# A change to a kernel

A Trainium2 kernel in raw Bass. Each change is traced through the code before it is run; then its result is given, and at the end why.

## The inputs

From the reference program:

~~~python
D_MODEL = 1024
BATCH = 1
SEQ = 256
DEPTH = 1
N_BRANCH = 4
BRANCH_W = D_MODEL // 2
DN_HEADS = 4
DN_DK = BRANCH_W // DN_HEADS
DN_DV = BRANCH_W // DN_HEADS
DN_CHUNK = 64
CONV_W = 4
GM_GROUPS = 4
GM_CH = BRANCH_W // GM_GROUPS
GM_CHUNK = 128
SW_HEADS = 8
SW_KV_HEADS = 2
SW_HD = BRANCH_W // SW_HEADS
SW_WINDOW = 128
SW_BLOCK = 128
MEM_LEN = 256
XM_HEADS = 4
XM_HD = BRANCH_W // XM_HEADS
EPS = 1e-6
NEG_INF = -1e30
IN_SPLITS = [
    3 * BRANCH_W,
    BRANCH_W,
    DN_HEADS,
    DN_HEADS,
    2 * BRANCH_W,
    BRANCH_W,
    SW_HEADS * SW_HD,
    SW_KV_HEADS * SW_HD,
    SW_KV_HEADS * SW_HD,
    BRANCH_W,
    XM_HEADS * XM_HD,
    BRANCH_W,
    N_BRANCH * D_MODEL,
]
D_IN = sum(IN_SPLITS)
DEPTH_2 = 2
N_MIXERS = 2
RMS_EPS = 1e-6
FFN_HIDDEN = 2816
Q_BLOCK = 128
NEG = -1e30
MLA_HEADS = 16
MLA_Q_LORA = 384
MLA_KV_LORA = 256
MLA_NOPE = 64
MLA_ROPE = 32
MLA_V = 64
ROPE_THETA = 10000.0
NSA_HEADS = 16
NSA_GROUPS = 4
NSA_QK = 64
NSA_V = 64
def setup_inputs(seed=0):
    out = dict(first_inputs(seed))
    for name, value in second_inputs(seed + 1).items():
        if name != "x":
            out[name + "_2"] = value
    return out
def setup_inputs(seed=0):
    import zlib
    import numpy as np
    out = dict(_drawn_inputs(seed))
    spreads = {}
    factors = {'norm_mem': 5.956,
     'sinks': 6.086,
     'ffn_norm_a_2': 8.0,
     'mix_norm_2': 8.0,
     'ffn_norm_b_2': 8.0,
     'final_norm_2': 32.648,
     'mla_q_norm_2': 8.0,
     'mla_kv_norm_2': 8.0,
     'nsa_cmp_pos_k_2': 22.44,
     'nsa_cmp_pos_v_2': 30.912,
     'rel_bias_2': 4.884}
    for name, (base, spread) in spreads.items():
        noise = np.random.default_rng([zlib.crc32(name.encode()), seed]).standard_normal(out[name].shape)
        drawn = base * np.exp(spread * noise) if base else spread * noise
        out[name] = __import__('jax').numpy.asarray(drawn.astype(out[name].dtype))
    for name, factor in factors.items():
        out[name] = (out[name] * factor).astype(out[name].dtype)
    return out
~~~

## The kernel

This version passes the check below. Parts that the changes do not touch are left out, as marked.

~~~python
import numpy as np
from contextlib import ExitStack
import concourse.bass as bass
from concourse import mybir
F32 = mybir.dt.float32
F32R = mybir.dt.float32r
ALU = mybir.AluOpType
ACT = mybir.ActivationFunctionType
AX = mybir.AxisListType
P = 128
S = 256
TT = S // P
D = 1024
KC = D // P
# ... lines 15 to 17 left out
EPS = 1e-6
# ... lines 19 to 63 left out
GATE_AND_UP = {f"f{f}{part}{i}" for f in range(4) for part in "gu" for i in range(FT)}
# ... lines 65 to 122 left out
def lay_out(a):
# ... lines 124 to 126 left out
    def narrow(w, c0, n):
        return cols(np.concatenate([w[:, c0:c0 + n], np.zeros((D, P - n), np.float32)], axis=1), 0, P)
# ... lines 129 to 156 left out
    for n in range(NBR):
        for h in range(2):
            for g in range(2):
                put(f"gate{n}{h}{g}", cols(w_in[512 * g:512 * g + 512], o_g + D * n + 512 * h, 512))
# ... lines 161 to 165 left out
    for f in range(4):
        ab, l = "ab"[f % 2], f // 2
        g, u, d = (a[f"ffn_{ab}_w_{x}_2"][l] for x in ("gate", "up", "down"))
        for i in range(FT):
            put(f"f{f}g{i}", cols(g, CW * i))
            put(f"f{f}u{i}", cols(u, CW * i))
            put(f"f{f}d{i}", cols(d[CW * i:CW * (i + 1)], 0, D))
# ... lines 173 to 175 left out
    last = np.concatenate([win_m[:, 512:640], np.zeros((D, 64), np.float32), rope, rope[:, 16:],
# ... lines 177 to 184 left out
    put("uk", cols(np.ascontiguousarray(kv[:, :, 0]).reshape(MLA_KVL, D), 0, D))
    put("uv", cols(np.ascontiguousarray(kv[:, :, 1]).reshape(MLA_KVL, D), 0, D))
    for n, name in enumerate(("nkc", "nvc", "nks", "nvs", "nkw", "nvw")):
        put(name, cols(win_n, D + CW * n))
# ... lines 189 to 204 left out
    tok = lambda v: v[0].reshape(TT, P, D).transpose(1, 0, 2)
# ... lines 206 to 209 left out
    arrays = {
# ... lines 211 to 213 left out
        "post": np.broadcast_to(a["norm_post"][0], (P, D)),
        "final": np.broadcast_to(a["final_norm_2"], (P, D)),
# ... lines 216 to 220 left out
def build(nc, A, out):
    ctx = ExitStack()
    with ctx:
# ... lines 224 to 230 left out
        x = sb("x", [P, TT, D])
        xs = sb("xs", [P, TT, D])
# ... lines 233 to 238 left out
        SCR = 14336
# ... lines 240 to 248 left out
        scr = sb("scr", [P, SCR])
# ... lines 250 to 286 left out
        at_buf = carve(scr, [("s", 1024), ("p", 1024)])
        at_s = [at_buf["s"][:, 0:512], at_buf["s"][:, 512:1024], xs[:, 0, 0:512]]
        at_p = [at_buf["p"][:, 512 * i:512 * i + 512] for i in range(2)]
        xm = carve(scr, [("k", 1024), ("v", 1040), ("q", 1024), ("z", 1024), ("y", 1024)], 2048)
        sw = carve(scr, [("v", 272), ("k", 1024), ("q", 2048), ("z", 1024), ("y", 1024)], 7184)
        gm = carve(scr, [("u", 1024), ("z", 1024), ("v", 1024), ("w", 512), ("wt", 512), ("sq", 1024)], 2048)
        dn = carve(scr, [("cin", 3120), ("cact", 3072), ("tok", 3072), ("kb", 1024), ("rw", 512),
                         ("kt", 1024), ("qt", 1024), ("qgt", 512), ("kd", 512)])
        mg = carve(scr, [("sg", 2048), ("prod", 2048), ("m", 2048), ("o", 2048), ("post", 1024)])
        ff = carve(scr, [("sg", 512), ("h", 512), ("g", 512), ("u", 512)])
        ml = carve(scr, [("buf", 2048), ("q", 4096), ("k", 4096), ("y", 2048), ("v1", 1040)])
# ... lines 298 to 300 left out
        mlb = carve(scr, [("sq", 1280), ("rows", 512)])
        ch_ = yth.rearrange("p n k s -> p (n k) s")[:, 4:9]
        cl_ = ytl.rearrange("p n k s -> p (n k) s")[:, 0:5]
        ns = carve(scr, [("q", 2048), ("qs", 4096), ("ks", 2048), ("bias", 4096), ("xk", 1280),
# ... lines 305 to 311 left out
        def s_(name):
            if name not in sems:
                sems[name] = ctx.enter_context(nc.semaphore(name))
            return sems[name]
        raw_here = [s_(f"raw_here{i}") for i in range(SLOTS)]
        w_high, w_low, w_used = s_("w_high"), s_("w_low"), s_("w_used")
        bank_done = [s_("bank_done0"), s_("bank_done1")]
# ... lines 319 to 362 left out
        class Chain:
            def __init__(self, eng, name):
                self.eng, self.sem, self.n = eng, s_(name), 0
# ... lines 366 to 375 left out
        TURNS = {
            "mem": (xs, 8, "mem") + NTM, "pre": (xs, 8, "pre", nth, ntl),
# ... lines 378 to 388 left out
        turned, turn_high, turn_low = s_("turned"), s_("turn_high"), s_("turn_low")
# ... lines 390 to 404 left out
        def act_turn(act, name, banks=slice(None)):
            _, _, gain, high_, _ = TURNS[name]
            for b, count, chunks in turn_banks(name)[banks]:
# ... lines 408 to 411 left out
                else:
                    for c in chunks:
                        at = 256 * (c - 2 * b)
                        last = nc.scalar.activation(high_[:, c, :], ps[b][:, at:at + 256], ACT.Copy,
                                                    scale=vcol(gain, c))
# ... lines 417 to 434 left out
        x_ready = s_("x_ready")
        UPDATES = ["post", "ffn0", "mla", "ffn1", "ffn2", "nsa", "ffn3"]
        NORM_OF = {"f0": "post", "mx0": "ffn0", "f1": "mla", "f2": "ffn1", "mx1": "ffn2", "f3": "nsa",
                   "final": "ffn3"}
        PARTS = 4
        def updated(name, part=PARTS - 1):
            return PARTS * UPDATES.index(name) + part + 1
        def by_rows(name):
            return NORM_OF[name].startswith("ffn")
        NORMS = ["mem", "pre", "post", "f0", "mx0", "f1", "f2", "mx1", "f3", "final"]
        SCALED = ["pre"]
        LATE = ["f0", "mx0", "f1", "f2", "mx1", "f3"]
        SPREAD = ["mem", "f0", "f1", "f2", "mx1", "f3"]
        norm_src = {"mem": scr[:, 0:TT * D].rearrange("p (t c) -> p t c", t=TT)}
        norm_ss = {n: tiny(TT) for n in NORMS}
        norm_ms = {n: tiny(TT) for n in NORMS}
        norm_rs = {n: tiny(TT) for n in NORMS}
        half_rs = {f"f{f}": tiny(TT) for f in range(4)}
        half_root = s_("half_root")
        power = tiny(16)
        one_col = tiny(1)
        mark_col = tiny(1)
        MEAN = D ** -0.5
        part_mean = {"post": tiny(TT * 2), "final": tiny(TT * 2)}
        squared, final_squared = s_("squared"), 4
        norm_sum, norm_root, norm_scaled = (s_(n) for n in ("norm_sum", "norm_root", "norm_scaled"))
        def act_norm(act, name, tiles=range(TT)):
            src = norm_src.get(name, x)
            for t in tiles:
# ... lines 464 to 467 left out
                if name in NORM_OF:
                    act.wait_ge(x_ready, updated(NORM_OF[name], 2 * t + 1 if name == "f0" else 2 + t))
                nc.scalar.activation(xs[:, t, :], src[:, t, :], ACT.Square,
                                     accum_out=norm_ss[name][:, t:t + 1]).then_inc(norm_sum, 1)
        def pool_norm(pool, ch, name, tiles=range(TT)):
            n = NORMS.index(name)
            for t in tiles:
                pool.wait_ge(norm_sum, TT * n + t + 1)
                ch.link(nc.gpsimd.tensor_scalar(norm_ms[name][:, t:t + 1], norm_ss[name][:, t:t + 1], 1.0 / D, EPS,
                                                ALU.mult, ALU.add))
                nc.gpsimd.tensor_tensor(norm_rs[name][:, t:t + 1], norm_ms[name][:, t:t + 1], power[:, 0:1],
                                        ALU.pow).then_inc(norm_root, 1)
        def pool_both_norms(pool, ch, name):
            n = NORMS.index(name)
            pool.wait_ge(norm_sum, TT * n + TT)
            ch.link(nc.gpsimd.tensor_scalar(norm_ms[name], norm_ss[name], 1.0 / D, EPS, ALU.mult, ALU.add))
            nc.gpsimd.tensor_tensor(norm_rs[name], norm_ms[name], power[:, 0:TT], ALU.pow).then_inc(norm_root, TT)
        def pool_first_part(pool, ch, name, t, count):
            pool.wait_ge(squared, count)
            part = part_mean[name][:, 2 * t:2 * t + 1]
            ch.mark(nc.gpsimd.tensor_scalar(part, part, 1.0, EPS, ALU.mult, ALU.add))
        def pool_last_part(pool, ch, name, t, count):
            at = TT * NORMS.index(name) + t + 1
            ch.join()
            pool.wait_ge(squared, count)
            nc.gpsimd.tensor_tensor(norm_ms[name][:, t:t + 1], part_mean[name][:, 2 * t:2 * t + 1],
                                    part_mean[name][:, 2 * t + 1:2 * t + 2], ALU.add).then_inc(norm_sum, 1)
            pool.wait_ge(norm_sum, at)
            nc.gpsimd.tensor_tensor(norm_rs[name][:, t:t + 1], norm_ms[name][:, t:t + 1], power[:, 0:1], ALU.pow)\
                .then_inc(norm_root, 1)
        def root_here(eng, name, t=TT - 1):
            eng.wait_ge(norm_root, TT * NORMS.index(name) + t + 1)
        def dve_norm(dve, name):
            src = norm_src.get(name, x)
            for t in range(TT):
                root_here(dve, name, t)
                nc.vector.tensor_scalar(xs[:, t, :], src[:, t, :], norm_rs[name][:, t:t + 1], None, ALU.mult)\
                    .then_inc(norm_scaled, 1)
        def pe_norm(pe, name):
            n = SCALED.index(name)
            for t in range(TT):
                pe.wait_ge(norm_scaled, TT * n + t + 1)
                for b, _, chunks in turn_banks(name):
                    for c in chunks:
                        at = 256 * (c - 2 * b) + P * t
                        last = nc.tensor.transpose(ps[b][:, at:at + P], xs[:, t, P * c:P * c + P], ident)
# ... lines 514 to 516 left out
        late_turned, late_high, late_low, late_spread, late_root = (
            s_("late_" + n) for n in ("turned", "high", "low", "spread", "root"))
        root_row = scr[:, SCR - 256:SCR]
# ... lines 520 to 522 left out
        def late_at(name, chunk):
            return KC * LATE.index(name) + chunk + 1
        def pair_at(name, chunk):
            return PARTS * LATE.index(name) + chunk // 2 + 1
        def pe_late_turn(pe, name, t, chunks, part):
            pe.wait_ge(x_ready, updated(NORM_OF[name], part))
# ... lines 529 to 532 left out
        def act_late_turn(act, name, chunks):
            for c in chunks:
                if c % 2 == 0:
                    act.wait_ge(late_turned, pair_at(name, c))
                ins = nc.scalar.activation(nth[:, c, :], late_bank(name, c), ACT.Copy, scale=vcol(LATE_GAIN[name], c))
# ... lines 538 to 545 left out
        def pool_late_root(pool, ch, name):
# ... lines 547 to 550 left out
            if name in half_rs:
                root_here(pool, name)
                nc.gpsimd.tensor_scalar(half_rs[name], norm_rs[name], 0.5, 1.0, ALU.mult, ALU.mult).then_inc(half_root, 1)
# ... lines 554 to 557 left out
        def pe_late_root(pe, name):
            root_here(pe, name)
            if name in LATE:
                pe.wait_ge(late_low, late_at(name, KC - 1))
            for t in range(TT):
                last = nc.tensor.transpose(root_bank(name)[:, P * t:P * t + P], across(norm_rs[name][:, t:t + 1]), ident)
            last.then_inc(late_spread, 1)
        def act_late_root(act, name):
            n = SPREAD.index(name)
            act.wait_ge(late_spread, n + 1)
            nc.scalar.activation(root_row[:, :], root_bank(name)[:, 0:S], ACT.Copy).then_inc(late_root, 1)
        def root_row_here(eng, name):
            eng.wait_ge(late_root, SPREAD.index(name) + 1)
# ... lines 571 to 610 left out
        def pe_plain(pe, name, kind, after=None, acts=NT_):
# ... lines 612 to 632 left out
        half_done = s_("half_done")
        def half_here(eng, name):
            eng.wait_ge(half_done, HALVES.index(name) + 1)
# ... lines 636 to 711 left out
        for h in range(XM_H):
            UNITS.append(dict(products=[(xm["q"][:, S * h:S * h + S], xm["k"][:, S * h:S * h + S])],
                              v=[v[:, h, :] for v in xm_v], d=P, causal=False, mask=None, scale=P ** -0.5))
        for h in range(SW_H):
            kv = h // (SW_H // SW_KV)
            UNITS.append(dict(products=[(sw_qs[:, h, :], k[:, kv, :]) for k in sw_ks],
                              v=[v[:, kv, :] for v in sw_v_], d=64, causal=True, mask=window, scale=SW_D ** -0.5))
        for h in range(MLA_H):
            UNITS.append(dict(products=[(r3(ml["q"], MLA_H)[:, h, :], r3(ml["k"], MLA_H)[:, h, :])],
                              v=[v[:, h, :] for v in ml_v_], d=64, causal=True, mask=causal, scale=None))
        for kk, vv in (("ks", "vs"), ("kw", "vw")):
            for h in range(NSA_H):
                g = h // NSA_R
                UNITS.append(dict(products=[(ns_qs[:, h, :], k[:, g, :]) for k in ns_ks[kk]],
                                  v=[v[:, g, :] for v in ns_v[vv]],
                                  d=64, causal=True, mask=r3(ns["bias"], NSA_H)[:, h, ::-1], scale=NSA_D ** -0.5))
# ... lines 728 to 731 left out
        at_scored, at_max, at_exp, at_turned, at_out, at_read = (
            s_(n) for n in ("at_scored", "at_max", "at_exp", "at_turned", "at_out", "at_read"))
        at_copied = [s_("at_copied0"), s_("at_copied1")]
        at_weighted = s_("at_weighted")
# ... lines 736 to 871 left out
        def act_units(act, first, n, lead, sinks=False, y=None, splits=(), behind={}):
            for a in range(first, first + n + 3):
# ... lines 874 to 877 left out
                if a < first + n:
# ... lines 879 to 889 left out
                    for t in (1, 0):
                        c = cols_of(u, t)
                        last = nc.scalar.activation(at_s[b][:, c], src[:, c], ACT.Exp,
                                                    scale=-1.0 if u["causal"] else u["scale"],
# ... lines 894 to 904 left out
        def dve_scores(dve, ch, a, sinks):
# ... lines 906 to 913 left out
            for t in (1, 0):
                c = cols_of(u, t)
                m = u["mask"] if t == 1 else u["mask"][:, P:2 * P]
                scale = q_negscale[:, t:t + 1] if u["scale"] is None else -u["scale"]
                most = neg_sink[:, a - SW0:a - SW0 + 1] if sinks else 3e38
                last = nc.vector.tensor_tensor_reduce(at_s[b][:, c], ps[a % 2][:, c], m, scale, most, ALU.add, ALU.min,
                                                      at_nm[r][:, t:t + 1])
            last.then_inc(at_max, 1)
        def dve_single_units(dve, ch, first, n, evac, lead, last_loads):
            for a in range(first, first + n + 4):
# ... lines 924 to 935 left out
                if a < first + n:
                    nc.vector.tensor_scalar(at_nm[a % RING], at_mx[a % RING], -UNITS[a]["scale"], None, ALU.mult)\
# ... lines 938 to 940 left out
        def dve_units(dve, ch, first, n, evac, lead, sinks=False, y=None, weigh=None, splits=()):
            for a in range(first, first + n + 5):
# ... lines 943 to 946 left out
                if ready:
# ... lines 948 to 950 left out
                    if sinks:
                        ch.mark(nc.vector.tensor_tensor(by_unit(at_sums[p % 3]), sums, by_unit(at_sinkexp[p % 3]), ALU.add))
# ... lines 953 to 976 left out
        zeroed, mixer_root = s_("zeroed"), s_("mixer_root")
        ZEROED = ["sw_k", "first_ones", "conv", "mla_ones", "xk", "xv", "vc", "cmp", "nsa_ones"]
        MIXERS = ["gm", "dn_in", "dn_out"]
        def zeroed_here(eng, name):
            eng.wait_ge(zeroed, ZEROED.index(name) + 1)
        def mixer_root_here(eng, name):
            eng.wait_ge(mixer_root, MIXERS.index(name) + 1)
        out_written = s_("out_written")
        first_here = [s_(f"first_here{b}") for b in range(3)]
        second_here = s_("second_here")
        first_high, first_low = s_("first_high"), s_("first_low")
        mem_here, ident_here, x_here, row_here = [s_("mem_here0"), s_("mem_here1")], s_("ident_here"), s_("x_here"), \
            s_("row_here")
# ... lines 990 to 995 left out
        sw_turned = s_("sw_turned")
        sw_vt = xm["q"][:, 0:S]
        gm_loaded, gm_sum, gm_vn, gm_wmask, gm_mixed, gm_y, gm_high, gm_low = (
            s_("gm_" + n) for n in ("loaded", "sum", "vn", "wmask", "mixed", "y",
# ... lines 1000 to 1018 left out
        d_kbt = xs[:, 0, :]
        d_level = xs[:, 1, 0:LEVELS * P].rearrange("p (l i) -> p l i", l=LEVELS)
# ... lines 1021 to 1025 left out
        (dn_conv, dn_act, dn_turn, dn_tok, dn_sum, dn_ready, dn_fm, dn_fa, dn_fd, dn_absz,
         dn_exps, dn_g, dn_gcs, dn_gcd, dn_egs, dn_diff, dn_ed, dn_kk, dn_la, dn_lm, dn_p, dn_pc, dn_y,
         dn_t, dn_u, dn_uc, dn_wc, dn_o0, dn_sc, dn_vnd, dn_osum, dn_out,
         dn_level, dn_tap0, dn_bas, dn_back, dn_side, dn_gcr) = (
            s_("dn_" + n) for n in ("conv", "act", "turn", "tok", "sum", "ready", "fm", "fa", "fd",
# ... lines 1031 to 1056 left out
        stack_high, stack_low = s_("stack_high"), s_("stack_low")
# ... lines 1058 to 1079 left out
        def dve_low_keys(keys, n, src, part=slice(None)):
            for (own, to, k), (_, _, high_) in list(zip(key_parts(keys[1], n), key_parts(keys[0], n)))[part]:
                last = nc.vector.tensor_tensor(k[to], src[own], high_[own].bitcast(F32), ALU.subtract)
            return last
        ff_gcross, ff_ucross, ff_gsum, ff_usum, ff_gnorm, ff_gate, ff_h, ff_hhigh, ff_hlow, ff_quarter = (
            s_("ff_" + n) for n in ("gcross", "ucross", "gsum", "usum", "gnorm", "gate", "h", "hhigh", "hlow",
# ... lines 1086 to 1093 left out
        def pe_ffn(pe, f, follow=None):
# ... lines 1095 to 1143 left out
            def down(t, c, i=None, first=False):
                weights_here(pe, t, i)
                pe.wait_ge(ff_hlow, val(c + 1, by(i, 1)))
                w = slot(t, 2, D)
# ... lines 1148 to 1155 left out
            def last_down(t, c):
                weights_here(pe, t)
                pe.wait_ge(ff_hlow, c + 1)
                w = slot(t, 2, D)
# ... lines 1160 to 1245 left out
        def dve_ffn(dve, f, follow=None, tail={}):
            tb = TILE[f"f{f}g0"]
            n0 = FT * f
            def gate_sum(c, i=None):
# ... lines 1250 to 1252 left out
                nc.vector.tensor_tensor(r3(ff["g"], 2), halves(gate_ps)[0], r3(ff["sg"], 2), ALU.add).then_inc(ff_gsum, 1)
# ... lines 1254 to 1256 left out
            def up_sum(c, i=None):
                dve.wait_ge(ff_ucross, val(c + 1, by(i, 1)))
                nc.vector.tensor_tensor(r3(ff["u"], 2), halves(up_ps)[0], r3(ff["u"], 2), ALU.add).then_inc(ff_usum, 1)
# ... lines 1260 to 1269 left out
            def update(q):
# ... lines 1271 to 1276 left out
                nc.vector.scalar_tensor_tensor(out=xo, in0=ps[2 * tt + half][:, :],
                                               scalar=half_rs[f"f{f}"][:, tt:tt + 1], in1=xo, op0=ALU.mult,
                                               op1=ALU.add).then_inc(x_ready, 1)
# ... lines 1280 to 1330 left out
        mg_sig, mg_mul, mg_add, mg_post = (s_("mg_" + n) for n in ("sig", "mul", "add", "post"))
# ... lines 1332 to 1420 left out
        def dve_merge_half(dve, n, half, turned_before=False):
# ... lines 1422 to 1429 left out
            for tt in range(TT):
# ... lines 1431 to 1438 left out
                nc.vector.tensor_tensor(mg["m"][:, c], old, mg["prod"][:, c], ALU.add).then_inc(mg_add, 1)
        (ml_chigh, ml_sum, ml_ms, ml_rs, ml_spread, ml_rows, ml_kvm, ml_kvhigh, ml_kvlow, ml_kr,
         ml_krd, ml_qrd, ml_q, ml_qa, ml_qd, ml_ka, ml_kd, ml_va, ml_vd, ml_v) = (
            s_("ml_" + n) for n in ("chigh", "sum", "ms", "rs", "spread", "rows", "kvm", "kvhigh",
# ... lines 1443 to 1460 left out
        (ns_w1, ns_tbl, ns_line, ns_linec, ns_lined, ns_bias, ns_hid, ns_kc, ns_cmpd, ns_vc,
         ns_cs, ns_cm, ns_ce, ns_posed, ns_ct, ns_ctc, ns_co, ns_cy, ns_pos, ns_gt, ns_gate) = (
            s_("ns_" + n) for n in ("w1", "tbl", "line", "linec", "lined", "bias", "hid", "kc",
                                    "cmpd", "vc", "cs", "cm", "ce", "posed", "ct", "ctc", "co", "cy",
                                    "pos", "gt", "gate"))
        n_gate = tiny(TT * 48)
        n_hid = [tiny(64), tiny(64)]
        n_pos, n_kc = tiny(2), tiny(NSA_G * 2 * NCMP)
        n_mx, n_sum, n_inv, n_cg = (tiny(TT * NSA_H) for _ in range(4))
        n_ag = [tiny(2 * TT) for _ in range(2)]
        kc2 = n_kc.rearrange("p (g two n) -> p g two n", g=NSA_G, two=2)
        w2s = sb("w2s", [P, 2, 64])
        poss = r3(tiny(CMP_L), 2)
        sc = xs[:, 0, :].rearrange("p (t h n) -> p t h n", t=TT, h=NSA_H)
        sct = xs[:, 1, :]
        gate3 = n_gate.rearrange("p (t h b) -> p t h b", t=TT, h=NSA_H)
        xx5 = [r3(ns["xk"], NSA_G + 1), r3(nl["xv"], NSA_G + 1)]
        w1s = nl["w1"].rearrange("p (m j f) -> p m j f", m=2, j=CMP_L // 2)
        vcd = r3(nl["vc"], NSA_G)
        nbias = r3(ns["bias"], NSA_H)
        ny = as3(nl["y"], TT)
# ... lines 1482 to 1488 stand in the diff
        def x_quarter(q):
            return x[:, q // 2, 512 * (q % 2):512 * (q % 2) + 512]
        block = ctx.enter_context(nc.Block())
        @block.sync
        def _(sp):
            sp.dma_start(norm_src["mem"][:, 0, :], A["mem"][:, 0, :]).then_inc(mem_here[0], 16)
            sp.dma_start(norm_src["mem"][:, 1, :], A["mem"][:, 1, :]).then_inc(mem_here[1], 16)
            for b in range(4):
                c = slice(512 * b, 512 * b + 512)
                sp.dma_start(raw[0][:, c], A["stream"][0, :, c]).then_inc(raw_here[0] if b == 3 else first_here[b], 16)
            for b, here in enumerate((second_here, raw_here[1])):
                c = slice(1024 * b, 1024 * b + 1024)
                sp.dma_start(raw[1][:, c], A["stream"][1, :, c]).then_inc(here, 16)
            for t in range(2, SLOTS):
                sp.dma_start(raw[t][:], A["stream"][t]).then_inc(raw_here[t], 16)
            for t in range(SLOTS, 2 * SLOTS):
                sp.wait_ge(w_low, t - SLOTS + 1)
                sp.dma_start(raw[t % SLOTS][:], A["stream"][t]).then_inc(raw_here[t % SLOTS], 16)
                if t == SLOTS:
                    sp.dma_start(x[:, :, :], A["x"]).then_inc(x_here, 16)
                    sp.dma_start(con[:, CON["upto"]:NCON], A["con"][:, CON["upto"]:NCON]).then_inc(row_here, 16)
                    sp.dma_start(row[:], A["row"]).then_inc(row_here, 16)
            def sp_tiles(sp, first, end):
                with sp.Fori(first, end) as i:
                    for c in range(SLOTS):
                        tile = sp.snap(i * SLOTS + c)
                        sp.wait_ge(w_low, i * SLOTS + (c - SLOTS + 1))
                        sp.dma_start(raw[c][:], A["stream"][bass.ds(tile, 1)].rearrange("o p w -> (o p) w"))\
                            .then_inc(raw_here[c], 16)
            def sp_tile(sp, t):
                sp.wait_ge(w_low, t - SLOTS + 1)
                sp.dma_start(raw[t % SLOTS][:], A["stream"][t]).then_inc(raw_here[t % SLOTS], 16)
            def sp_turned_queries(sp):
                sp.wait_ge(ml_qd, 2)
                for j in range(4):
                    for n in range(2):
                        sp.dma_start(mq[64 + 32 * n:96 + 32 * n, 4 * j:4 * j + 4, :], ml_turned[n][32 * j:32 * j + 32])\
                            .then_inc(ml_qrd, 16)
            latent = TILE["uv"] // SLOTS
            sp_tiles(sp, 2, latent)
            for t in range(SLOTS * latent, SLOTS * latent + SLOTS):
                sp_tile(sp, t)
                if t == TILE["uv"]:
                    sp_turned_queries(sp)
# ... lines 1533 to 1542 stand in the diff
            nc.gpsimd.memset(sw["k"], 0.0).then_inc(zeroed, 1)
            ch.mark(nc.gpsimd.memset(power, -0.5))
            ch.link(nc.gpsimd.memset(one_col, 1.0))
            for v in xm_v + sw_v_:
                last = nc.gpsimd.memset(v[:, :, v.shape[2] - 1:v.shape[2]], 1.0)
            last.then_inc(zeroed, 1)
            pool.wait_ge(ident_here, 16)
            pool_late_root(pool, ch, "mem")
            pool_norm(pool, ch, "pre")
            pool.wait_ge(turn_low, turn_done("ym"))
            pool.dma_start(gm["w"], A["spatial"].rearrange("p g q -> p (g q)")).then_inc(gm_loaded, 16)
            pool.dma_start(xs[:, 1, 0:LEVELS * P], A["level"]).then_inc(dn_level, 16)
            pool.wait_ge(gm_sum, TT)
            ch.link(nc.gpsimd.tensor_scalar(gm_ms, gm_ss, 1.0 / BW, EPS, ALU.mult, ALU.add))
            nc.gpsimd.tensor_tensor(gm_rs, gm_ms, power[:, 0:TT], ALU.pow).then_inc(mixer_root, 1)
            pool.wait_ge(gm_low, 1)
            nc.gpsimd.memset(cin[:, :, 0:3], 0.0).then_inc(zeroed, 1)
            pool.wait_ge(dn_sum, 2)
            ch.link(nc.gpsimd.tensor_scalar(d_ms, d_ss, 1.0, EPS, ALU.mult, ALU.add))
            nc.gpsimd.tensor_tensor(d_rs, d_ms, power, ALU.pow).then_inc(mixer_root, 1)
            pool.wait_ge(dn_osum, 1)
            ch.link(nc.gpsimd.tensor_scalar(d_om, d_os, 1.0 / P, EPS, ALU.mult, ALU.add))
            nc.gpsimd.tensor_tensor(d_or, d_om, power[:, 0:PAIRS], ALU.pow).then_inc(mixer_root, 1)
            pool.wait_ge(turn_low, turn_done("ya"))
            pool.dma_start(mg["post"], A["post"]).then_inc(mg_post, 16)
# ... lines 1568 to 1570 left out
            for t in range(TT):
                pool_first_part(pool, ch, "post", t, t + 1)
            for t in range(TT):
                pool_last_part(pool, ch, "post", t, TT + t + 1)
# ... lines 1575 to 1581 left out
            root_here(pool, "mx0")
            pool.wait_ge(ml_ms, 2)
            nc.gpsimd.tensor_tensor(m_rs, m_ms, power[:, 0:4], ALU.pow).then_inc(ml_rs, 1)
# ... lines 1585 to 1589 left out
            pool.wait_ge(x_ready, updated("mla"))
# ... lines 1591 to 1601 left out
            nc.gpsimd.memset(nl["vc"], 0.0).then_inc(zeroed, 1)
            pool_late_root(pool, ch, "f2")
            pool.wait_ge(ns_lined, 16)
            pool.dma_start(nbias, bass.AP(line.tensor, S - P + 1, [[1, P], [2 * S, NSA_H], [1, S]]))\
                .then_inc(ns_bias, 16)
            pool_late_root(pool, ch, "mx1")
            nc.gpsimd.memset(xs[:, 0, :], 0.0).then_inc(zeroed, 1)
            pool.wait_ge(ns_hid, 1)
            for v in ns_v["vs"] + ns_v["vw"]:
                last = nc.gpsimd.memset(v[:, :, NSA_D:NSA_D + 1], 1.0)
            last.then_inc(zeroed, 1)
            pool.wait_ge(ns_cy, 4)
            for q in range(NSA_H):
                pool.wait_ge(at_read, NSA0 + 2 * q + 2)
                if q >= NSA_H // 2:
                    pool.wait_ge(at_weighted, q - NSA_H // 2 + 1)
                yo = pair_of_heads(ny, 2 * q % NSA_H, NSA_D)
# ... lines 1619 to 1627 stand in the diff
                for name in names[1:3]:
                    act_step(act, name)
                act_late_turn(act, norm, range(4))
                act_norm(act, norm, (0,))
                act_step(act, names[3])
                act_late_turn(act, norm, range(4, KC))
                act_norm(act, norm, (1,))
            act.dma_start(con[:, 0:CON["upto"]], A["con"][:, 0:CON["upto"]]).then_inc(ident_here, 16)
            act_norm(act, "mem", (0,))
            act.wait_ge(ident_here, 16)
            for b in range(4):
                c = slice(512 * b, 512 * b + 512)
                act_turn(act, "mem", slice(b, b + 1))
                act.wait_ge(raw_here[0] if b == 3 else first_here[b], 16)
                nc.scalar.activation(high_of(0, c), raw[0][:, c], ACT.Copy).then_inc(w_high if b == 3 else first_high, 1)
            for b in range(2):
                c = slice(1024 * b, 1024 * b + 1024)
# ... lines 1645 to 1653 left out
            act.wait_ge(norm_sum, TT)
# ... lines 1655 to 1658 left out
            root_here(act, "mem")
            for t in range(TT):
# ... lines 1661 to 1665 left out
                bank_read(f"mv{t}", nc.scalar.activation(xm_v[t][:, :, 0:P], r3(pair_bank("mv0", t)[:, :], XM_H), ACT.Copy,
                                                         scale=norm_rs["mem"][:, t:t + 1]))
# ... lines 1668 to 1683 left out
            act_units(act, XM0, XM_H, lambda part: None if part else act_step(act, "swq0"),
# ... lines 1685 to 1698 left out
            act_units(act, SW0, SW_H, lambda part: None, sinks=True)
# ... lines 1700 to 1725 left out
            for j in range(6):
                name = f"dn{j}"
                act_step(act, name)
                if j == 3:
# ... lines 1730 to 1732 left out
                    ch.link(nc.scalar.activation(d_l, d_az, ACT.Exp, scale=-1.0))
# ... lines 1734 to 1737 left out
                for c in (2 * j, 2 * j + 1):
                    last = nc.scalar.activation(cact[:, c, :], cin[:, c, 0:S], ACT.Copy, scale=vcol("conv", c))
# ... lines 1740 to 1808 left out
            def out_squares(pair_, t):
                nc.scalar.activation(xs[:, t, 512 * pair_:512 * pair_ + 512], ps[OUT_BANKS[2 * pair_ + t]][:, :], ACT.Square,
                                     scale=MEAN, accum_out=part_mean["post"][:, 2 * t + pair_:2 * t + pair_ + 1])\
                    .then_inc(squared, 1)
# ... lines 1813 to 1826 left out
            nc.scalar.activation(nt_["line"][0:NSA_H, :], ps[6][0:NSA_H, :], ACT.Copy, scale=NSA_D ** 0.5)\
# ... lines 1828 to 1830 left out
            for j in range(3):
# ... lines 1832 to 1834 left out
                for c in (2 * j, 2 * j + 1):
                    src = bank[:, S * (c % 2):S * (c % 2) + S]
                    if c < 3:
                        nc.scalar.activation(ch_[:, c, :], src, ACT.Copy, scale=vcol("qn", c))
                    elif c < 5:
                        nc.scalar.activation(m_kv[:, c - 3, :], src, ACT.Copy, scale=vcol("kvn", c - 3))
# ... lines 1841 to 1866 left out
            def act_v(part):
                if part:
# ... lines 1869 to 1889 left out
            def act_token_values(name, dst):
                bank = r3(read_bank(act, name), TT)
                for t in range(TT):
                    last = nc.scalar.activation(dst[t][:, :, 0:NSA_D], r3(bank[:, t, :], NSA_G), ACT.Copy,
                                                scale=norm_rs["mx1"][:, t:t + 1])
# ... lines 1895 to 1905 left out
            act_step(act, "nvs")
            act.wait_ge(ns_bias, 16)
            act_keys("nks", ns_ks["ks"])
            for t in range(TT):
                act.wait_ge(ns_cm, t + 1)
                k = min(NCMP, (P * t + P - CMP_L) // CMP_ST + 1)
                nc.scalar.activation(sc[:, t, :, 0:k], sc[:, t, :, 0:k], ACT.Exp, scale=NSA_D ** -0.5)\
                    .then_inc(ns_ce, 1)
            act_token_values("nvs", ns_v["vs"])
            act_step(act, "nkw")
            act_keys("nkw", ns_ks["kw"])
            def act_vw(part):
                if part:
                    act_token_values("nvw", ns_v["vw"])
            act_units(act, NSA0, 2 * NSA_H, act_vw, y="nsy", splits=("nvw", "nsao0"))
            act_added(act, "f3", [f"nsao{j}" for j in range(4)])
            act_ffn(act, 3)
            def final_square(q):
# ... lines 1924 to 1941 stand in the diff
            for b in range(4):
                c = slice(512 * b, 512 * b + 512)
                dve_turn(dve, "mem", slice(b, b + 1))
                if b == 3:
                    dve.wait_ge(w_high, 1)
                else:
                    dve.wait_ge(first_high, b + 1)
                nc.vector.tensor_tensor(low_of(0, c), raw[0][:, c], high_of(0, c).bitcast(F32), ALU.subtract)\
                    .then_inc(w_low if b == 3 else first_low, 1)
            for b in range(2):
                c = slice(1024 * b, 1024 * b + 1024)
                if b:
                    dve.wait_ge(w_high, 2)
                else:
                    dve.wait_ge(first_high, 4)
                nc.vector.tensor_tensor(low_of(1, c), raw[1][:, c], high_of(1, c).bitcast(F32), ALU.subtract)\
                    .then_inc(w_low if b else first_low, 1)
            dve_step(dve, "mk0")
# ... lines 1960 to 1972 left out
            def dve_lead(part, name, z):
                if part == 0:
# ... lines 1975 to 1982 left out
            dve_single_units(dve, ch, XM0, XM_H, xm_evac, lambda part: dve_lead(part, "swq0", ("xmz0", "xmz1")),
# ... lines 1984 to 1997 left out
            def dve_whole_split(part):
                if part == 0:
# ... lines 2000 to 2027 left out
            for b in range(2):
                for t in range(TT):
                    src = ps[1 + b].rearrange("p (g t c) -> p g t c", g=2, t=TT)[:, :, t, :]
                    dst = gm["sq"].rearrange("p (g t c) -> p g t c", g=4, t=TT)[:, 2 * b:2 * b + 2, t, :]
                    ch.mark(nc.vector.tensor_tensor(dst, src, bs[:, 2 * b:2 * b + 2, :], ALU.add))
# ... lines 2033 to 2039 left out
            for j in range(6):
# ... lines 2041 to 2043 left out
                if j == 1:
                    dve.wait_ge(dn_bas, 1)
                    ch.link(nc.vector.tensor_copy(d_ba, ps[3][:, 0:16]))
                    ch.link(nc.vector.tensor_tensor(r3(d_z, TT), r3(d_ba, TT)[:, :, DN_H:2 * DN_H],
                                                    r3(rowof("dtb", PAIRS), TT), ALU.add))
                    nc.vector.scalar_tensor_tensor(out=d_az, in0=d_z, scalar=-1.0, in1=d_z, op0=ALU.mult,
                                                   op1=ALU.max).then_inc(dn_absz, 1)
                if j == 3:
                    dve.wait_ge(dn_exps, 3)
                    ch.link(nc.vector.scalar_tensor_tensor(out=d_sp, in0=d_z, scalar=0.0, in1=d_l, op0=ALU.max,
                                                           op1=ALU.add))
                    nc.vector.scalar_tensor_tensor(out=d_g, in0=d_sp, scalar=-1.0, in1=d_ea, op0=ALU.mult,
                                                           op1=ALU.mult).then_inc(dn_g, 1)
                for tap in range(1, 4):
                    for c in (2 * j, 2 * j + 1):
                        w = vcol("conv", 12 * tap + c)
                        ins = nc.vector.scalar_tensor_tensor(out=cact[:, c, :], in0=cin[:, c, tap:tap + S],
                                                             scalar=w, in1=cact[:, c, :], op0=ALU.mult,
                                                             op1=ALU.add)
# ... lines 2063 to 2078 left out
            nc.vector.tensor_reduce(d_ss[:, 0:8], sqb[:, 0], AX.X, ALU.add).then_inc(dn_sum, 1)
# ... lines 2080 to 2178 left out
            nc.vector.tensor_reduce(d_os, r3(d_P, PAIRS), AX.X, ALU.add).then_inc(dn_osum, 1)
# ... lines 2180 to 2196 left out
            dve.wait_ge(mg_post, 16)
            def out_gain(pair_, t):
                c = slice(512 * pair_, 512 * pair_ + 512)
                dve.wait_ge(squared, TT * pair_ + t + 1)
# ... lines 2201 to 2207 left out
            for t in range(TT):
# ... lines 2209 to 2211 left out
                root_here(dve, "post", t)
                for half in range(2):
                    c = slice(512 * half, 512 * half + 512)
                    nc.vector.scalar_tensor_tensor(out=x[:, t, c], in0=as3(mg["o"], TT)[:, t, c],
                                                   scalar=norm_rs["post"][:, t:t + 1], in1=x[:, t, c],
                                                   op0=ALU.mult, op1=ALU.add).then_inc(x_ready, 1)
# ... lines 2218 to 2238 left out
            ch.mark(nc.vector.tensor_tensor(kr[96:128, 0:S], mrot[96:128, 0, :], mrot[64:96, 1, :], ALU.add))
            dve_step(dve, "uq0")
            root_here(dve, "mx0")
            ch.link(nc.vector.tensor_scalar(m_e, norm_ms["mx0"], EPS, None, ALU.mult))
            dve.wait_ge(ml_sum, 1)
            for n, width in enumerate((MLA_QL, MLA_KVL)):
                c = slice(TT * n, TT * n + TT)
                nc.vector.scalar_tensor_tensor(out=m_ms[:, c], in0=ps[6][:, c], scalar=1.0 / width, in1=m_e,
                                               op0=ALU.mult, op1=ALU.add).then_inc(ml_ms, 1)
# ... lines 2248 to 2278 left out
            def dve_v(part):
                if part == 0:
# ... lines 2281 to 2285 left out
            def add_to_x(norm, names):
                def add(half, t):
# ... lines 2288 to 2292 left out
                    bank_read(names[2 * half + t], nc.vector.tensor_tensor(xo, xo, pair_bank(first_, t)[:, :], ALU.add))
                    wait_bank(dve, names[2 * half + t])
                    nc.vector.tensor_copy(mark_col, one_col).then_inc(x_ready, 1)
                dve_step(dve, names[0])
                add(0, 0)
                dve_step(dve, names[1])
                add(0, 1)
                dve_step(dve, names[2])
                add(1, 0)
                dve_late_turn(dve, norm, range(4))
                add(1, 1)
# ... lines 2304 to 2308 left out
            for m, name in enumerate(("nkc", "nvc")):
                if name == "nkc":
                    root_here(dve, "mx1")
# ... lines 2312 to 2324 left out
            for j in range(4):
# ... lines 2326 to 2331 left out
                if j == 0:
# ... lines 2333 to 2335 left out
                    ch.link(nc.vector.tensor_tensor(n_gt, n_gt, bank[0:48, 0:S], ALU.add))
                    ch.link(nc.vector.tensor_tensor(n_gt, n_gt, bank[64:112, 0:S], ALU.add))
# ... lines 2338 to 2340 left out
            def low_keys(n, keys, part=slice(None)):
                dve.wait_ge(stack_high, STACKED + 4 + 2 + n + 1)
                ins = dve_low_keys(keys, NSA_G, r3(ns["new"], 2), part)
                if part.stop is None:
# ... lines 2345 to 2367 left out
            for t in range(TT):
# ... lines 2369 to 2373 left out
                ch.link(nc.vector.tensor_tensor(st, got[:, t, :, 0:k], bias, ALU.add))
# ... lines 2375 to 2378 left out
            for t in range(TT):
# ... lines 2380 to 2382 left out
                ch.link(nc.vector.tensor_reduce(n_sum[:, c], sc[:, t, :, 0:k], AX.X, ALU.add))
# ... lines 2384 to 2399 left out
                        r3(ps[(2, 3, 6, 7)[n]], 8), bc(n_cg[:, NSA_H * t + h0:NSA_H * t + h0 + 8], 64), ALU.mult)\
                        .then_inc(ns_cy, 1)
            dve.wait_ge(ns_cy, 4)
            dve.wait_ge(ns_bias, 16)
            def nsa_weigh(p, inv):
                q = p - NSA0 // 2
                h, branch = 2 * q % NSA_H, 1 + 2 * q // NSA_H
                return nc.vector.tensor_tensor(by_unit(n_ag[p % 2]), by_unit(inv),
                                               gate3[:, :, h:h + 2, branch].rearrange("p t u -> p u t"), ALU.mult)
            def nsa_evac(p, o, inv):
                q = p - NSA0 // 2
                if q >= 2:
                    dve.wait_ge(at_weighted, q - 1)
                return nc.vector.tensor_tensor(ns_new(q), o, spread(n_ag[p % 2], NSA_D), ALU.mult)
            dve_units(dve, ch, NSA0, 2 * NSA_H, nsa_evac, lambda part: low_keys(1, ns_ks["kw"], (slice(0, 2), slice(2, None))[part]), y="nsy", weigh=nsa_weigh, splits=("nvw",))
            add_to_x("f3", [f"nsao{j}" for j in range(4)])
            def with_gain(t):
                dve.wait_ge(mg_post, 32)
# ... lines 2418 to 2431 stand in the diff
                for _ in range(n):
                    nc.tensor.matmul(out_, w, a, start=True, stop=True)
            zeroed_here(pe, "sw_k")
            pe_idle_products(sw["k"][:, 0:P], sw["k"][:, 256:512], 4, ps[6][:, 0:S])
            pe.wait_ge(ident_here, 16)
            for t in range(TT):
                pe.wait_ge(mem_here[t], 16)
                for b, _, chunks in turn_banks("mem"):
                    for c in chunks:
                        at = 256 * (c - 2 * b) + P * t
                        last = nc.tensor.transpose(ps[b][:, at:at + P], norm_src["mem"][:, t, P * c:P * c + P], ident)
                    if t == TT - 1:
                        last.then_inc(turned, 1)
            pe_idle_products(sw["k"][:, 0:P], sw["k"][:, 256:512], 3, ps[6][:, 0:S])
            w, out_ = slot(0, KC, CW), ps[bank_of("mk0")]
            for k in range(KC):
                if k % 2 == 0:
                    pe.wait_ge(turn_low, turn_at["mem"] + k // 2 + 1)
# ... lines 2450 to 2722 left out
            for j in range(3):
                t = TILE[f"uq{j}"]
                weights_here(pe, t)
                for b in range(2):
# ... lines 2727 to 2741 left out
                    if j == b and j < 2:
# ... lines 2743 to 2745 left out
                        else:
                            root_here(pe, "mx0")
                        for tt in range(TT):
                            root = (m_rs[:, TT:2 * TT] if j else norm_rs["mx0"])[:, tt:tt + 1]
                            last = nc.tensor.transpose(pair(ps[7], TT * j + tt), across(root), ident)
# ... lines 2751 to 2757 left out
            for c in range(8):
                last = by_feature(ps[4 + c // 2][:, S * (c % 2):S * (c % 2) + S], slot(t, 2, D), P * c, C_, 2, 3)
# ... lines 2760 to 2765 left out
            def v_part(n, bank):
                return by_token(bank[:, :], slot(TILE["uv"], 2, D), 512 * (n % 2), 512, C_, 2, n // 2, 3)
# ... lines 2768 to 2774 left out
            def rest_of_v(part):
                if part == 0:
# ... lines 2777 to 2839 left out
            for t in range(TT):
# ... lines 2841 to 2843 left out
                for g in range(NSA_G):
                    last = nc.tensor.transpose(pair(ps[t], g), xs[:, 0, 512 * t + P * g:512 * t + P * g + P], ident)
# ... lines 2846 to 2861 left out
            def window_values(part):
                pe_half(pe, "nvw", "T", part)
                if part:
# ... lines 2865 to 2872 left out
def kernel(**inputs):
# ... lines 2874 to 2878 left out
    out = nc.dram_tensor("out", (P, TT, D), F32, kind="ExternalOutput").ap()
# ... lines 2880 to 2882 left out
    return np.ascontiguousarray(np.asarray(y).transpose(1, 0, 2)).reshape(1, S, D)
~~~

## The check

Each version is built for the chip and then run in the instruction-level simulator with its race detector on. The run must end, and the outputs must be finite and agree with the reference within bounds. A version can fail by a data race, a semaphore race, a deadlock, NaN or inf, wrong values, a read of memory that it has not written, or a refusal by the build. The simulator fills memory that was never written with NaN and refuses most reads of bytes that still belong to an earlier tile. The race detector takes semaphore waits and drains, with what follows from them, as order. Queue order serves between TensorE's matmuls and transposes, except in the row-tile case below; on another engine it does not order a compute instruction's write after an earlier compute instruction's read, whatever the distance. It also counts as data races, when nothing orders them, two engines on one PSUM bank and 32-partition quadrant, reads included; two matmuls from different row tiles of one tiling mode into one bank and quadrant; and two Pool instructions in which different Q7 cores both read or both write the same 16 partitions, the cores being counted from each operand's start partition. A wait on an engine's compute instruction covers its earlier compute instructions. Most reads of SBUF or PSUM bytes last written under another tensor's name are refused, padding included.

## Change 1, to the kernel above

~~~diff
--- before.py
+++ after.py
@@ -1482,7 +1482,8 @@
         BIAS_ROWS = BUCKETS + 1
         def ns_new(q):
             return ns["new"][:, S * (q % 2):S * (q % 2) + S].rearrange("p (u t d) -> p u t d", u=2, t=TT)
-        first_scaled, final_weighted = s_("first_scaled"), s_("final_weighted")
+        first_scaled, final_weighted, second_weighted = (
+            s_(n) for n in ("first_scaled", "final_weighted", "second_weighted"))
         final_gain = scr[:, 4096:4096 + D]
         def finished(q):
             return scr[:, 6144 + 512 * q:6656 + 512 * q]
@@ -1533,10 +1534,9 @@
             sp_tiles(sp, latent + 1, NT // SLOTS)
             for t in range(NT // SLOTS * SLOTS, NT):
                 sp_tile(sp, t)
-            for t in range(TT):
-                sp.wait_ge(norm_scaled, TT * len(SCALED) + t + 1)
-                sp.dma_start(out[:, t, 512:1024], finished(2 * t + 1)).then_inc(out_written, 16)
-            sp.wait_ge(out_written, 16 * PARTS)
+            sp.wait_ge(norm_scaled, TT * len(SCALED) + 1)
+            sp.dma_start(out[:, 1, 512:1024], finished(3)).then_inc(out_written, 16)
+            sp.wait_ge(out_written, 16 * 3)
         @block.gpsimd
         def _(pool):
             ch = Chain(pool, "pool_chain")
@@ -1619,9 +1619,16 @@
                 nc.gpsimd.tensor_tensor(yo, yo, ns_new(q), ALU.add).then_inc(at_weighted, 1)
             pool_late_root(pool, ch, "f3")
             pool.dma_start(final_gain, A["final"]).then_inc(mg_post, 16)
-            for t in range(TT):
-                pool_first_part(pool, ch, "final", t, final_squared + 2 * t + 1)
-                pool_last_part(pool, ch, "final", t, final_squared + 2 * t + 2)
+            pool_first_part(pool, ch, "final", 0, final_squared + 1)
+            pool_last_part(pool, ch, "final", 0, final_squared + 2)
+            root_here(pool, "final", 0)
+            pool.wait_ge(mg_post, 32)
+            pool.wait_ge(x_ready, updated("ffn3", 1))
+            nc.gpsimd.tensor_tensor(finished(1), x_quarter(1), final_gain[:, 512:1024], ALU.mult).then_inc(second_weighted, 1)
+            pool.wait_ge(second_weighted, 1)
+            pool.wait_ge(norm_sum, TT * NORMS.index("final") + 2)
+            nc.gpsimd.tensor_scalar(norm_rs["final"][:, 1:2], norm_ms["final"][:, 1:2], EPS, 1.0, ALU.add, ALU.mult)\
+                .then_inc(norm_root, 1)
         @block.scalar
         def _(act):
             def act_added(act, norm, names):
@@ -1924,18 +1931,23 @@
                 act.wait_ge(x_ready, updated("ffn3", q))
                 nc.scalar.activation(xs[:, q // 2, 512 * (q % 2):512 * (q % 2) + 512], x_quarter(q), ACT.Square, scale=MEAN,
                                      accum_out=part_mean["final"][:, q:q + 1]).then_inc(squared, 1)
-            def final_scale(t):
-                act.wait_ge(final_weighted, t + 1)
-                root_here(act, "final", t)
-                nc.scalar.activation(finished(2 * t), finished(2 * t), ACT.Copy, scale=norm_rs["final"][:, t:t + 1])\
-                    .then_inc(first_scaled, 1)
-                act.wait_ge(first_scaled, t + 1)
-                act.dma_start(out[:, t, 0:512], finished(2 * t)).then_inc(out_written, 16)
+            def final_scale(q):
+                return nc.scalar.activation(finished(q), finished(q), ACT.Copy,
+                                            scale=norm_rs["final"][:, q // 2:q // 2 + 1]).then_inc(first_scaled, 1)
             for q in range(3):
                 final_square(q)
+            act.wait_ge(final_weighted, 1)
+            root_here(act, "final", 0)
             final_scale(0)
-            final_square(3)
+            act.wait_ge(second_weighted, 1)
             final_scale(1)
+            act.wait_ge(first_scaled, 2)
+            act.dma_start(out[:, 0, :], scr[:, 6144:6144 + D]).then_inc(out_written, 16)
+            act.wait_ge(final_weighted, 2)
+            root_here(act, "final", 1)
+            final_scale(2)
+            act.wait_ge(first_scaled, 3)
+            act.dma_start(out[:, 1, 0:512], finished(2)).then_inc(out_written, 16)
         @block.vector
         def _(dve):
             ch = Chain(dve, "dve_chain")
@@ -2418,14 +2430,15 @@
                 dve.wait_ge(x_ready, updated("ffn3", 2 * t))
                 nc.vector.tensor_tensor(finished(2 * t), x_quarter(2 * t), final_gain[:, 0:512], ALU.mult)\
                     .then_inc(final_weighted, 1)
-            def with_root(t):
-                root_here(dve, "final", t)
-                nc.vector.scalar_tensor_tensor(out=finished(2 * t + 1), in0=x_quarter(2 * t + 1),
-                                               scalar=norm_rs["final"][:, t:t + 1], in1=final_gain[:, 512:1024],
-                                               op0=ALU.mult, op1=ALU.mult).then_inc(norm_scaled, 1)
             dve_ffn(dve, 3, tail={1: lambda: with_gain(0), 2: lambda: with_gain(1)})
-            for t in range(TT):
-                with_root(t)
+            part, mean, root = part_mean["final"][:, 2:3], norm_ms["final"][:, 1:2], norm_rs["final"][:, 1:2]
+            dve.wait_ge(squared, final_squared + 3)
+            dve.wait_ge(x_ready, updated("ffn3", 3))
+            nc.vector.tensor_tensor_reduce(xs[:, 1, 512:1024], x_quarter(3), x_quarter(3), 1.0 / D, part, ALU.mult, ALU.add,
+                                           mean).then_inc(norm_sum, 1)
+            root_here(dve, "final", 1)
+            nc.vector.scalar_tensor_tensor(out=finished(3), in0=x_quarter(3), scalar=root, in1=final_gain[:, 512:1024],
+                                           op0=ALU.mult, op1=ALU.mult).then_inc(norm_scaled, 1)
         @block.tensor
         def _(pe):
             def pe_idle_products(w, a, n, out_):
~~~

### Trace

1. The diff, hunk by hunk.
   - Names: `second_weighted` is a new semaphore.
   - SP: two stores of second halves become one of `finished(3)`. It waits on `norm_scaled` at `TT * len(SCALED) + 1`, and the last wait is `16 * 3`.
   - Pool: tile 0 keeps first part, last part and pow. Pool then writes `finished(1)` and computes `norm_rs["final"][:, 1:2]` itself with a `tensor_scalar`.
   - Act: three squares, not four; `final_scale` goes by quarter 0, 1, 2; two stores.
   - DVE: `with_root` is gone. A `tensor_tensor_reduce` writes `norm_ms["final"][:, 1:2]` and raises `norm_sum`; one `scalar_tensor_tensor` writes `finished(3)`.

2. Store counts. Act issues `out[:, 0, :]` and `out[:, 1, 0:512]`; SP issues `out[:, 1, 512:1024]`. Three stores at 16 give 48, and `sp.wait_ge(out_written, 16 * 3)` asks for 48. The increments of two queues are unordered, but only the full total is awaited. `SCALED` has one name, so `dve_norm` brings `norm_scaled` to 2 and the final instruction brings it to 3, which is the awaited `2*1 + 1`. Both counts agree.

3. Pool's `finished(1)`. It is `scr[:, 6656:7168]`. Does Pool read finished data? `pool.wait_ge(x_ready, updated("ffn3", 1))` covers quarter 1 and `pool.wait_ge(mg_post, 32)` covers the gain load. All operands are SBUF, legal for GpSimd. Act's `final_scale(1)` follows `act.wait_ge(second_weighted, 1)`, and its scale column 0 follows `root_here(act, "final", 0)`. The earlier tenant of these columns is `ns["ks"]` (6144 to 8192), read by TensorE long before the ffn3 products; the x_ready wait stands behind products that come after the attention. This access is ordered.

4. Act's stores. `scr[:, 6144:7168]` is exactly `finished(0)` and `finished(1)`, and `act.wait_ge(first_scaled, 2)` counts both scalings. The second store waits for 3. `final_scale(2)` waits on `final_weighted` at 2 and on the root of tile 1. The removed waits per tile each have a counterpart.

5. DVE's reduce. `squared` at `final_squared + 3` means Act's quarter-2 sum in `part_mean["final"][:, 2:3]` has landed. The argument order is that of `dve_scores`: scale, start value, two ops, accumulator. The sum is part + Σ x²/D, and Act's part already carries scale `MEAN` = D^-0.5 inside the square, so the mean over 1024 features is right, without EPS. The scratch output `xs[:, 1, 512:1024]` was last used by Act and earlier engines; waiting on Act's third square covers Act's earlier writes. Both tensor inputs are the same slice, so they start in one quadrant. Legal as printed.

6. The count of `norm_sum`. "final" is index 9 in `NORMS`, so before the end the count is 18.
   - Pool's `pool_last_part` for tile 0 adds 1 by the `tensor_tensor` that writes `norm_ms[:, 0:1]`, then does `pool.wait_ge(norm_sum, at)` with at = 2*9 + 0 + 1 = 19, then pow reads that column.
   - DVE's reduce also adds 1, for column 1.

   Can DVE's increment arrive before Pool's wait at 19 is met by Pool's own add? DVE's gates are `squared >= final_squared + 3` and `x_ready >= updated("ffn3", 3)`. `squared` comes from Act, which runs `final_square(q)` for q = 0, 1, 2 with only x_ready waits between. `x_ready` comes from DVE itself. Neither needs Pool's tile-0 add. DVE's `with_gain` waits only for `mg_post` at 32, a load Pool issues before `pool_first_part`. No printed gate puts the DVE increment after Pool's add or after Pool's wait.

7. A schedule for step 6. Pool is slow after issuing the gain load. Act finishes three squares, DVE finishes update 3 and the reduce: `norm_sum` is 19. Pool issues its add; its wait at 19 is already satisfied by DVE, and the pow may read `norm_ms[:, 0:1]` before the add has landed. The Trainium skill's GPSIMD page says a Pool core does not wait for the other cores between instructions, and that completion gates only what waits on the semaphore. Here each core reads only its own partitions, but the wait at 19 still has two unordered candidates for its increment. In the former code both increments of "final" came from Pool in sequence, so 19 had one meaning. Now it has two. The likely timing, Pool first, does not remove the missing order. The later wait at `TT * 9 + 2` = 20 needs both increments and is sound.

8. The root of tile 1. `nc.gpsimd.tensor_scalar(norm_rs[...1:2], norm_ms[...1:2], EPS, 1.0, ALU.add, ALU.mult)` computes (ms + EPS) · 1.0. Does anything raise it to -0.5 afterwards? Tile 0 uses `power` with `ALU.pow`, and `power` is -0.5. For tile 1 the column goes straight to Act's `final_scale(2)` and DVE's `scalar=root`. So tile 1 is multiplied by its mean square, not by the inverse root. The two agree only if the mean square is 1, and no printed line makes the residual stream so. Tokens 128 to 255 come out finite and wrong.

9. Deadlock. Pool's last instruction needs 20 on `norm_sum`: its own 19th and DVE's. DVE waits for `norm_root` at 20 from Pool after that. Act waits for `second_weighted` from Pool, which needs only the first two squares and quarter 1. Act's three squares precede all its waits on Pool, so DVE's squared count arrives. No cycle appears.

10. Weighing. Two faults stand: the ambiguous `norm_sum` wait at 19, present in the order graph whatever the timing, and the missing power for tile 1, certain but seen only when outputs are compared after the run. The race check watches the run itself, so the semaphore race is expected to be met first, with wrong values behind it. The rest of the diff computes and stores the whole output, so it does not read plainly as a timing stub.

Verdict before the run: it fails with a semaphore race (chance of passing: 2 in 100).

### Result

The version failed with a semaphore race.

~~~text
SemaphoreRace: DVE (I-9906) increments semaphore 114:norm_sum from 19 to 20 and is not ordered after Pool (I-333)'s wait for it >= 19, which can be met by Pool (I-331) (incremented it to 19) and also by this update: on hardware the wait may pass after either.
~~~

## Trying a fix

Steps 6 and 7 found it: DVE's I-9906 is the `tensor_tensor_reduce` raising `norm_sum`, Pool's I-331 the tile-0 add, I-333 the pow behind the wait for 19. DVE must follow that wait. Step 8's missing power in tile 1 would surface next, so it is mended too.

~~~diff
--- before.py
+++ after.py
@@ -1628,5 +1628,6 @@
             pool.wait_ge(second_weighted, 1)
             pool.wait_ge(norm_sum, TT * NORMS.index("final") + 2)
-            nc.gpsimd.tensor_scalar(norm_rs["final"][:, 1:2], norm_ms["final"][:, 1:2], EPS, 1.0, ALU.add, ALU.mult)\
+            ch.link(nc.gpsimd.tensor_scalar(norm_ms["final"][:, 1:2], norm_ms["final"][:, 1:2], EPS, 1.0, ALU.add, ALU.mult))
+            nc.gpsimd.tensor_tensor(norm_rs["final"][:, 1:2], norm_ms["final"][:, 1:2], power[:, 0:1], ALU.pow)\
                 .then_inc(norm_root, 1)
         @block.scalar
@@ -2435,4 +2436,5 @@
             dve.wait_ge(squared, final_squared + 3)
             dve.wait_ge(x_ready, updated("ffn3", 3))
+            root_here(dve, "final", 0)
             nc.vector.tensor_tensor_reduce(xs[:, 1, 512:1024], x_quarter(3), x_quarter(3), 1.0 / D, part, ALU.mult, ALU.add,
                                            mean).then_inc(norm_sum, 1)
~~~

`norm_root` reaches 19 only by the tile-0 pow, which follows Pool's wait, so DVE's increment can no longer meet it. That pow needs only Act's first two squares, so no cycle forms. No semaphore is added and `norm_root` still ends at 20. The added pow gives tile 1 its inverse root; `ch.link` likely orders the in-place add before it, as elsewhere. What remains is a fault in the new accumulator use or in left-out scratch lifetimes. Chance of passing: 85 in 100.

The patched version passed the check.

The run bears out the new order: the race is gone and outputs agree, though not on a chip. The patch cures the fault; it gives up the overlap of DVE's reduce with Pool's tile-0 root, which a separate semaphore would keep. "needs only Act's first two squares" is too narrow: the pow also needs Pool's add and earlier queue. `ch.link`'s body is left out. Neither hunk was run alone.

## Why change 1 failed

The settled rule for a wait for at least a count decides it: an uncounted increment is safe when it is ordered after the wait, or after the increments that the wait counted, and races when it is ordered after neither and the wait can also be met by it. Before the change Pool alone raised `norm_sum` for "final", in its own queue order, so each threshold had one meaning. The second fault breaks a plain rule: the scale of a norm is the mean square plus `EPS` raised to -0.5, and tile 1 was left without that power.

On a chip the wait could pass early and let the pow read `norm_ms` before the add landed. The Trainium skill's GPSIMD page warns of partitions written by a different core, whereas here each core reads its own, so harm is not settled.

The trace in hindsight. The trace's forecast was right, and steps 6 and 7 decided it. The message confirms the pair of updates and leaves step 7's stale read not run.

Step 9 says `second_weighted` "needs only the first two squares and quarter 1"; the code also has `pool.wait_ge(mg_post, 32)` before that product. Pool issues the gain load earlier, so no cycle follows. Step 6 says `with_gain` "waits only for `mg_post` at 32"; it also waits for `x_ready`, which DVE itself raises, so the step's conclusion holds.

Step 8's second fault, tile 1 scaled by its mean square plus `EPS` without a power, stands in the failing code and was not run to a comparison by itself. The patched version does not have it: it adds `EPS` to `norm_ms` in place and then uses `power[:, 0:1]` with `ALU.pow`.

The former tenants of the buffers in steps 3 and 5 rest partly on left-out lines.

To carry over. When an instruction that raises a semaphore moves to another engine, recheck every wait on that semaphore: a threshold that one engine's increments used to meet in sequence becomes ambiguous if the new increment can also meet it, unless the wait needs all the increments, or the new increment is ordered after that wait, or after the increments it counted, or has its own semaphore.
